# A change to a kernel

A Trainium2 kernel in Tile. Each change is traced through the code before it is run; then its result is given, and at the end why.

## The inputs

From the reference program:

~~~python
D_MODEL = 1024
BATCH = 1
SEQ = 128
DEPTH = 1
DEC_BATCH = 1
DEC_SEQ = 1024
PAST_LEN = 256
GRID_W = 64
N_HEADS_A = 4
HEAD_K = 128
HEAD_V = 128
D_A = N_HEADS_A * HEAD_V
CONV_K = 5
CHUNK = 64
N_GROUPS_B = 4
POOL_WINDOWS = (2, 4, 8, 16)
D_B = 512
GROUP_B = D_B // N_GROUPS_B
D_FF = 2816
N_MOD = 6
EPS = 1e-6
D_IN = 4 * D_A + 4 * N_HEADS_A + D_B + 2 * D_MODEL
kernel_name = "hybrid_deltanet_pool_diffusion_step"
_drawn_inputs = setup_inputs
def setup_inputs(seed: int = 0) -> dict:
    key = jax.random.key(seed)
    ks = jax.random.split(key, 24)
    f32 = jnp.float32
    def nrm(k, shape, scale):
        return jax.random.normal(k, shape, f32) * scale
    dt = jnp.exp(jax.random.uniform(ks[14], (DEPTH, 2, N_HEADS_A), f32, math.log(1e-3), math.log(1e-1)))
    return {
        'x_prompt': nrm(ks[0], (BATCH, SEQ, D_MODEL), 1.0),
        'x_sample': nrm(ks[1], (DEC_BATCH, DEC_SEQ, D_MODEL), 1.0),
        'state_delta': nrm(ks[2], (DEC_BATCH, DEPTH, 2, N_HEADS_A, HEAD_K, HEAD_V), HEAD_K ** -0.5),
        'c': nrm(ks[3], (DEC_BATCH, D_MODEL), 1.0),
        'c_ctx': nrm(ks[4], (D_MODEL,), 1.0),
        'w_mod': nrm(ks[5], (DEPTH, D_MODEL, N_MOD * D_MODEL), 0.5 * D_MODEL ** -0.5),
        'b_mod': nrm(ks[6], (DEPTH, N_MOD * D_MODEL), 0.01),
        'g_pre_mix': 1.0 + nrm(ks[7], (DEPTH, D_MODEL), 0.02),
        'g_post_mix': 1.0 + nrm(ks[8], (DEPTH, D_MODEL), 0.02),
        'g_pre_ffn': 1.0 + nrm(ks[9], (DEPTH, D_MODEL), 0.02),
        'g_post_ffn': 1.0 + nrm(ks[10], (DEPTH, D_MODEL), 0.02),
        'w_in': nrm(ks[11], (DEPTH, D_MODEL, D_IN), D_MODEL ** -0.5),
        'conv_w': nrm(ks[12], (DEPTH, CONV_K, 3 * D_A), CONV_K ** -0.5),
        'a_log': jnp.log(jax.random.uniform(ks[13], (DEPTH, 2, N_HEADS_A), f32, 1.0, 16.0)),
        'dt_bias': dt + jnp.log(-jnp.expm1(-dt)),
        'g_onorm': 1.0 + nrm(ks[15], (DEPTH, HEAD_V), 0.02),
        'w_a_proj': nrm(ks[16], (DEPTH, D_A, D_MODEL), D_A ** -0.5),
        'w_pool': nrm(ks[17], (DEPTH, N_GROUPS_B, GROUP_B, GROUP_B), GROUP_B ** -0.5),
        'pool_scale': 1.0 + nrm(ks[18], (DEPTH, D_B), 0.02),
        'w_b_proj': nrm(ks[19], (DEPTH, D_B, D_MODEL), D_B ** -0.5),
        'w_o': nrm(ks[20], (DEPTH, D_MODEL, D_MODEL), D_MODEL ** -0.5),
        'w_up': nrm(ks[21], (DEPTH, D_MODEL, 2 * D_FF), D_MODEL ** -0.5),
        'w_down': nrm(ks[22], (DEPTH, D_FF, D_MODEL), D_FF ** -0.5),
    }
def setup_inputs(seed=0):
    import zlib
    import numpy as np
    out = dict(_drawn_inputs(seed))
    spreads = {}
    factors = {'state_delta': 5.954,
     'b_mod': 2.935,
     'g_post_mix': 8.0,
     'g_pre_ffn': 22.248,
     'g_post_ffn': 32.565,
     'g_onorm': 37.376,
     'pool_scale': 25.844}
    for name, (base, spread) in spreads.items():
        noise = np.random.default_rng([zlib.crc32(name.encode()), seed]).standard_normal(out[name].shape)
        drawn = base * np.exp(spread * noise) if base else spread * noise
        out[name] = __import__('jax').numpy.asarray(drawn.astype(out[name].dtype))
    for name, factor in factors.items():
        out[name] = (out[name] * factor).astype(out[name].dtype)
    return out
~~~

## The kernel

This version passes the check below. Parts that the changes do not touch are left out, as marked.

~~~python
from collections import deque
from contextlib import ExitStack
import numpy as np
import concourse.bass as bass
import concourse.tile as tile
from concourse import mybir
from concourse._compat import with_exitstack
F32 = mybir.dt.float32
F32R = mybir.dt.float32r
AF = mybir.ActivationFunctionType
ALU = mybir.AluOpType
PSUM = bass.MemoryType.PSUM
DRAM = bass.MemoryType.DRAM
P = 128
D = 1024
T_CTX = 128
T_LAT = 1024
T = T_CTX + T_LAT
NT = T // P
CH = 384
NCH = T // CH
H = 4
NFF = 22
GRID_W = 64
GRID_H = T_LAT // GRID_W
WINDOWS = (2, 4, 8, 16)
# ... lines 27 to 32 stand in the diff
C_U, C_L, C_ONE = 0, P, 2 * P
def tokpos(t):
    return t if t < T_CTX else t + 2
def make_consts():
    i = np.arange(P)
    u = (i[:, None] <= i[None, :]).astype(np.float32)
    lo = (i[:, None] >= i[None, :]).astype(np.float32)
# ... lines 40 to 44 left out
    consts = np.concatenate([eye, u - eye, lo - eye, (u - 1) * big, (lo - 1) * big, sel], axis=1)
    sums = np.concatenate([u, lo, np.ones((P, P), np.float32)], axis=1)
    rc = np.zeros((4, T), np.float32)
# ... lines 48 to 50 left out
    for g, w in enumerate(WINDOWS):
# ... lines 52 to 61 left out
def hybrid_layer(ctx: ExitStack, tc: tile.TileContext, ins, outs, dbg=None):
    nc = tc.nc
    PE, DVE, ACT, POOL, SP = nc.tensor, nc.vector, nc.scalar, nc.gpsimd, nc.sync
    I = ins
    y_ctx, y_lat, new_state = outs
    const = ctx.enter_context(tc.tile_pool(name="const", bufs=1))
    slots = ctx.enter_context(tc.tile_pool(name="slots", bufs=33))
    wts = ctx.enter_context(tc.tile_pool(name="wts", bufs=2))
# ... lines 70 to 73 left out
    def slot(dtype=F32, name="s"):
        uid[0] += 1
        return slots.tile([P, SL], dtype, tag="s", name=f"{name}{uid[0]}")
    def small(shape, tag, bufs=4, dtype=F32):
        uid[0] += 1
        return tmp.tile(shape, dtype, tag=tag, bufs=bufs, name=f"{tag}{uid[0]}")
# ... lines 80 to 85 left out
    def v3(ap, a, b, o=0):
        return ap[:, o:o + a * b].rearrange("p (a b) -> p a b", b=b)
# ... lines 88 to 92 left out
    wstate = {"raw": 0, "split": 0, "used": 0}
    wraw, wsplit = {}, {}
    lo_eng = [DVE]
    def w_load():
# ... lines 97 to 101 left out
        t = wts.tile([P, 1024], F32, tag="raw", bufs=2, name=f"wraw{i}")
# ... lines 103 to 108 left out
        SP.dma_start(out=v, in_=src)
        wraw[i] = (t, n)
    def w_split():
        i = wstate["split"]
        if i >= len(wq):
            return
        while wstate["raw"] <= i:
            w_load()
        wstate["split"] += 1
        t, n = wraw.pop(i)
        hi = wts.tile([P, 1024], F32R, tag="hi", bufs=2, name=f"whi{i}")
        lo = wts.tile([P, 1024], F32R, tag="lo", bufs=2, name=f"wlo{i}")
        ACT.activation(out=hi[:, 0:n], in_=t[:, 0:n], func=AF.Copy)
        lo_eng[0].tensor_tensor(out=lo[:, 0:n], in0=t[:, 0:n], in1=hi[:, 0:n].bitcast(F32), op=ALU.subtract)
        wsplit[i] = (hi, lo)
    def w_get():
        i = wstate["used"]
        while wstate["split"] <= i:
            w_split()
        wstate["used"] += 1
        return wsplit.pop(i)
    def w_ahead():
        while wstate["split"] <= wstate["used"] and wstate["split"] < len(wq):
            w_split()
        while wstate["raw"] < wstate["split"] + 2 and wstate["raw"] < len(wq):
            w_load()
    def split(src, hi, lo):
        ACT.activation(out=hi, in_=src, func=AF.Copy)
        DVE.tensor_tensor(out=lo, in0=src, in1=hi.bitcast(F32), op=ALU.subtract)
    def split_scaled(src, scale, bias, hi, lo):
        n = src.shape[-1]
        ACT.activation(out=hi, in_=src, func=AF.Identity, scale=scale, bias=bias if bias is not None else 0.0)
        t = small([P, CH], "sp", 2)
        if bias is not None:
            DVE.tensor_scalar(out=t[:, 0:n], in0=src, scalar1=scale, scalar2=bias, op0=ALU.mult, op1=ALU.add)
        else:
            DVE.tensor_scalar(out=t[:, 0:n], in0=src, scalar1=scale, scalar2=None, op0=ALU.mult)
        POOL.tensor_tensor(out=lo, in0=t[:, 0:n], in1=hi.bitcast(F32), op=ALU.subtract)
    def sqrt_cols(x, n, inverse):
        s = small([P, 16], "rs1", 2)[:, 0:n]
# ... lines 149 to 152 left out
        DVE.reciprocal(out=r, in_=s)
        DVE.tensor_tensor(out=a, in0=r, in1=r, op=ALU.mult)
        DVE.tensor_tensor(out=a, in0=a, in1=x, op=ALU.mult)
        DVE.tensor_scalar(out=a, in0=a, scalar1=-0.5, scalar2=1.5, op0=ALU.mult, op1=ALU.add)
        DVE.tensor_tensor(out=y, in0=r, in1=a, op=ALU.mult)
# ... lines 158 to 164 left out
        DVE.tensor_scalar(out=x, in0=ss, scalar1=1.0 / D, scalar2=EPS, op0=ALU.mult, op1=ALU.add)
# ... lines 166 to 171 left out
        if dbg is not None and name in dbg:
            SP.dma_start(out=dbg[name], in_=src)
    with tc.manual_schedule():
        cst = const.tile([P, NCONST], F32, name="cst")
        ident = cst[:, C_ID:C_ID + P]
        SP.dma_start(out=cst, in_=I["consts"])
        crow = slot(name="crow")[0:16, 0:P]
        SP.dma_start(out=crow[0:8], in_=I["c_ctx"].rearrange("(k p) -> k p", p=P))
        SP.dma_start(out=crow[8:16], in_=I["c"][0].rearrange("(k p) -> k p", p=P))
# ... lines 181 to 196 left out
        SP.dma_start(out=crw, in_=I["conv_w"][0].rearrange("t (m p) -> (t m) p", p=P))
# ... lines 198 to 263 left out
        pt = psd("vt")
        PE.transpose(pt[:, 0:nvec], vrow[0:nvec], ident[0:nvec, 0:nvec])
        ACT.copy(out=vcol, in_=pt[:, 0:nvec])
        ccol = const.tile([P, 60], F32, name="ccol")
        pt = psd("ct")
        PE.transpose(pt[:, 0:60], crw, ident[0:60, 0:60])
        ACT.copy(out=ccol, in_=pt[:, 0:60])
        csil = slot(name="csil")[0:16, 0:P]
        ACT.activation(out=csil, in_=crow, func=AF.Silu)
        pt = psd("cs")
        PE.transpose(pt[:, 0:16], csil, ident[0:16, 0:16])
        cT = const.tile([P, 8, 32], F32, name="cT")
        POOL.memset(cT, 0.0)
        DVE.tensor_copy(out=cT[:, :, 0:2], in_=pt[:, 0:16].rearrange("p (c k) -> p k c", c=2))
        pad = [const.tile([P, 1158], F32, name=f"pad{i}") for i in range(2)]
        for t in pad:
            POOL.memset(t[:, 0:2], 0.0)
            POOL.memset(t[:, 130:132], 0.0)
            POOL.memset(t[:, 1156:1158], 0.0)
# ... lines 283 to 293 left out
        def mod_cols(v, part, out):
# ... lines 295 to 299 left out
            DVE.tensor_tensor(out=out, in0=pm[:, 0:16].rearrange("p (k c) -> p c k", c=2),
                              in1=bc_mid(b, 2), op=ALU.add)
        grow_d = dram.tile([4, D], F32, name="grow_d")
        def mod_rows(v, part, g_name, slot_i):
            ga, gb = slot(name="gra")[0:2, 0:D], slot(name="grb")[0:2, 0:D]
            SP.dma_start(out=ga, in_=I["b_mod"][0:1, v * D:(v + 1) * D].to_broadcast([2, D]))
            SP.dma_start(out=gb, in_=I[g_name].to_broadcast([2, D]))
            for n in range(2):
                pm = psd("modr")
                PE.matmul(pm[0:2, :], cst[:, C_SEL:C_SEL + 2], part[:, n * 512:(n + 1) * 512], start=True, stop=True)
                cs = slice(n * 512, (n + 1) * 512)
                DVE.tensor_tensor(out=ga[:, cs], in0=pm[0:2, :], in1=ga[:, cs], op=ALU.add)
                DVE.tensor_tensor(out=ga[:, cs], in0=ga[:, cs], in1=gb[:, cs], op=ALU.mult)
            SP.dma_start(out=grow_d[2 * slot_i:2 * slot_i + 2, :], in_=ga)
# ... lines 314 to 317 left out
        def make_A(A, gname):
            g = vcol[:, vpos[gname]:vpos[gname] + 8]
            DVE.tensor_scalar(out=A, in0=A, scalar1=1.0, scalar2=None, op0=ALU.add)
# ... lines 321 to 330 left out
        for v, tiles, out in ((1, wm1, A1), (0, wm0, B1)):
# ... lines 332 to 337 left out
        h_hi = [slot(F32R, "hh") for _ in range(8)]
        h_lo = [slot(F32R, "hl") for _ in range(8)]
        def norm_steps(c, xs, A, B, dst):
            for k in range(8):
# ... lines 342 to 344 left out
                hi, lo = dst(k)
                for a, b, cond in ([(0, P, 0), (P, CH, 1)] if c == 0 else [(0, CH, 1)]):
                    split_scaled(pt[:, a:b], A[:, cond, k:k + 1], B[:, cond, k:k + 1], hi[:, a:b], lo[:, a:b])
                yield
        def norm_chunk(c, xs, A, B, dst, fill=None):
            for _ in norm_steps(c, xs, A, B, dst):
                if fill:
                    fill(500)
        bg = deque()
        def flush_bg():
            while bg:
                bg.popleft()()
        def gemm(nk, act, evac, m=P, w=None, chunks=range(NCH)):
            hi, lo = w or w_get()
            for c in chunks:
                pt = psg()
                o = pt[0:m, 0:CH]
                for k in range(nk):
                    a_hi, a_lo = act(k, c)
                    wh, wl = hi[:, k * m:(k + 1) * m], lo[:, k * m:(k + 1) * m]
# ... lines 365 to 367 left out
                    if c == 0 and k == 1 and w is None:
                        w_ahead()
                    if bg:
                        bg.popleft()()
                    yield 490
                evac(c, o)
        def h_dst(c):
            cs = slice(c * CH, (c + 1) * CH)
            return lambda k: (h_hi[k][:, cs], h_lo[k][:, cs])
        def h_at(k, c):
            return h_hi[k][:, c * CH:(c + 1) * CH], h_lo[k][:, c * CH:(c + 1) * CH]
        def conv_task(dst, m):
            pb = pad[pad_i[0] % 2]
            pad_i[0] += 1
            def evac(c, o):
                if c == 0:
                    ACT.copy(out=pb[:, 2:130], in_=o[:, 0:128])
                    ACT.copy(out=pb[:, 132:388], in_=o[:, 128:384])
                else:
                    ACT.copy(out=pb[:, 4 + c * CH:4 + (c + 1) * CH], in_=o)
# ... lines 388 to 402 stand in the diff
        d_raw = {}
        def window_sum(q, x, y, n, w, pos, out):
            p = w // 2
            a, b = x, y
            v = 2
            while v <= w:
                r = w // 2 - v // 2
                s, e = p - r, p + n + r
                d = v // 4
                lo, hi = (s - 1, s) if v == 2 else (s - d, s + d)
                o = out if v == w else pos(b, s, e)
                q("tensor_tensor", out=o, in0=pos(a, lo, lo + e - s), in1=pos(a, hi, hi + e - s), op=ALU.add)
                a, b = b, a
                v *= 2
        def pool_group(g, u, eng, queue):
            w = WINDOWS[g]
            p = w // 2
            def q(f, **kw):
                queue.append(lambda: getattr(eng, f)(**kw))
# ... lines 422 to 425 left out
            SP.dma_start(out=rcb[:, 0:T], in_=I["rc"][g:g + 1].to_broadcast([P, T]))
            def pads(v, lo, hi):
                queue.append(lambda: eng.memset(lo, 0.0))
                queue.append(lambda: eng.memset(hi, 0.0))
# ... lines 430 to 433 left out
            for half in range(2):
                nr = GRID_H // 2
                a0 = T_CTX + half * nr * GRID_W
                va, vb = v3(t0, nr, LW), v3(t1, nr, LW)
                pads(va, va[:, :, 0:p], va[:, :, p + GRID_W:LW])
                q("tensor_copy", out=va[:, :, p:p + GRID_W], in_=v3(u, nr, GRID_W, a0))
                window_sum(q, va, vb, GRID_W, w, lambda t, a, b: t[:, :, a:b], v3(s, nr, GRID_W, a0))
            LH = GRID_H + w
            grid = v3(s, GRID_H, GRID_W, T_CTX)
            for half in range(2):
                ncol = GRID_W // 2
                va, vb = v3(t0, LH, ncol), v3(t1, LH, ncol)
                cs = slice(half * ncol, (half + 1) * ncol)
                pads(va, va[:, 0:p], va[:, p + GRID_H:LH])
                q("tensor_copy", out=va[:, p:p + GRID_H, :], in_=grid[:, :, cs])
                window_sum(q, va, vb, GRID_H, w, lambda t, a, b: t[:, a:b, :], grid[:, :, cs])
# ... lines 450 to 455 stand in the diff
            split(s[:, 0:T], hi[:, 0:T], lo[:, 0:T])
            d_act[g] = (hi, lo)
        def u_task(g):
            u = slot(name="u")
            def evac(c, o):
                ACT.copy(out=u[:, c * CH:(c + 1) * CH], in_=o)
            yield from gemm(8, h_at, evac)
            if g == 3:
                now = deque()
                pool_group(g, u, POOL, now)
                while now:
                    now.popleft()()
            else:
                pool_group(g, u, DVE, bg)
        abt = []
        def ab_task():
            abt.append(slot(name="ab"))
            abs_ = abt[0][0:16]
            def evac(c, o):
                ACT.copy(out=abs_[:, c * CH:(c + 1) * CH], in_=o)
# ... lines 476 to 478 left out
        def gate_prep(fill):
            pt = psd("abT")
            abs_ = abt.pop()[0:16]
# ... lines 482 to 485 left out
            SP.dma_start(out=dtb, in_=I["dt_bias"].rearrange("o d h -> o (d h)").to_broadcast([P, 8]))
            SP.dma_start(out=alg, in_=I["a_log"].rearrange("o d h -> o (d h)").to_broadcast([P, 8]))
# ... lines 488 to 494 left out
            xa, ax, e, s2, q, t1 = (slot(name="gp") for _ in range(6))
            xa, ax, e, s2, q, t1 = (t[:, 0:72] for t in (xa, ax, e, s2, q, t1))
            beta = col("beta")
            fill(1500)
            DVE.tensor_tensor(out=w3(xa), in0=ab[:, 0:8, :], in1=bc_last(dtb, NT), op=ALU.add)
            ACT.activation(out=w3(beta), in_=ab[:, 8:16, :], func=AF.Sigmoid)
            DVE.scalar_tensor_tensor(out=ax, in0=xa, scalar=-1.0, in1=xa, op0=ALU.mult, op1=ALU.max)
            ACT.activation(out=e, in_=ax, func=AF.Exp, scale=-1.0)
            DVE.tensor_scalar(out=t1, in0=e, scalar1=2.0, scalar2=None, op0=ALU.add)
# ... lines 504 to 508 left out
            for i in range(n_terms - 1, 0, -1):
                DVE.scalar_tensor_tensor(out=q, in0=q, scalar=1.0 / (2 * i + 1), in1=s2, op0=ALU.add, op1=ALU.mult)
            DVE.scalar_tensor_tensor(out=q, in0=q, scalar=1.0, in1=t1, op0=ALU.add, op1=ALU.mult)
            DVE.tensor_scalar(out=xa, in0=xa, scalar1=0.0, scalar2=None, op0=ALU.max)
            DVE.scalar_tensor_tensor(out=q, in0=q, scalar=2.0, in1=xa, op0=ALU.mult, op1=ALU.add)
# ... lines 514 to 516 left out
            fill(4000)
            pc = psd("gc")
            sums = slot(name="sums")
            SP.dma_start(out=sums[:, 0:3 * P], in_=I["sums"])
# ... lines 521 to 526 left out
            DVE.tensor_tensor(out=t1, in0=pc[:, 72:144], in1=gc, op=ALU.subtract)
            ACT.activation(out=col("egc"), in_=gc, func=AF.Exp)
            ACT.activation(out=col("edl"), in_=t1, func=AF.Exp)
            ACT.activation(out=col("egl"), in_=pc[:, 72:144], func=AF.Exp)
            DVE.tensor_scalar(out=col("negc"), in0=gcol["egc"], scalar1=-1.0, scalar2=None, op0=ALU.mult)
            fill(1500)
            pr = psd("gcT")
            PE.transpose(pr[0:72, 0:P], gc, ident)
# ... lines 535 to 540 stand in the diff
        mb_d = dram.tile([8, P, T], F32, name="mb_d")
        sg_d = dram.tile([8, P, T], F32, name="sg_d")
        xn_d = dram.tile([T, D], F32, name="xn_d")
        D_next = {}
        def decay(h):
            out = []
            for d in range(2):
                t = slot(name="D")
                o = (d * 4 + h) * NT
                SP.dma_start(
                    out=v3(t, NT, P),
# ... lines 552 to 554 left out
                POOL.tensor_tensor(out=v3(t, NT, P), in0=v3(t, NT, P), in1=bc_mid(cst[:, cm:cm + P], NT), op=ALU.add)
                out.append(t)
# ... lines 557 to 563 left out
        def delta_head(h, qC, kC, vC, fill, prev_final):
# ... lines 565 to 567 left out
            def gcs(name, d, c=None):
                o = (d * 4 + h) * NT
                return gcol[name][:, o:o + NT] if c is None else gcol[name][:, o + c:o + c + 1]
# ... lines 571 to 574 left out
            IN = D_next[h]
            ssk = small([P, 16], "ssk", 2)
            ssq = small([P, 16], "ssq", 2)
            kT, vT = slot(name="kT"), slot(name="vT")
            for c in range(NT):
                pt = psd("tr")
                PE.transpose(pt[:, 0:P], tk(kC, c), ident)
# ... lines 582 to 593 stand in the diff
            ske = small([P, 16], "ske", 2)[:, 0:NT]
            sqe = small([P, 16], "sqe", 2)[:, 0:NT]
            rk = small([P, 16], "rk", 2)[:, 0:NT]
            DVE.tensor_scalar(out=ske, in0=ssk[:, 0:NT], scalar1=EPS, scalar2=None, op0=ALU.add)
            DVE.tensor_scalar(out=sqe, in0=ssq[:, 0:NT], scalar1=EPS, scalar2=None, op0=ALU.add)
            DVE.reciprocal(out=rk, in_=ske)
            bp, bn, bl = [], [], []
            for d in range(2):
                b1 = small([P, 16], f"bp{d}", 2)[:, 0:NT]
                b2 = small([P, 16], f"bn{d}", 2)[:, 0:NT]
                b3 = small([P, 16], f"bl{d}", 2)[:, 0:NT]
                DVE.tensor_tensor(out=b1, in0=gcs("beta", d), in1=rk, op=ALU.mult)
                DVE.tensor_scalar(out=b2, in0=b1, scalar1=-1.0, scalar2=None, op0=ALU.mult)
                DVE.tensor_tensor(out=b3, in0=b1, in1=gcs("edl", d), op=ALU.mult)
                bp.append(b1)
                bn.append(b2)
                bl.append(b3)
            W = [slot(name="W") for _ in range(2)]
            for c in range(NT):
# ... lines 613 to 619 stand in the diff
                                             in1=IN[d][:, cs], op0=ALU.mult, op1=ALU.mult)
                for d in range(2):
                    DVE.tensor_tensor(out=IN[d][:, cs], in0=pt[:, P:2 * P], in1=IN[d][:, cs], op=ALU.mult)
            Wv = [v3(w, NT, P) for w in W]
            WD = slot(name="WD")
            WDv = WD[:, 0:2 * NT * 32].rearrange("p (d c s) -> p d c s", d=2, c=NT)
            for b in range(4):
                bs = slice(32 * b, 32 * b + 32)
                DVE.transpose(out=WDv[bs, 0], in_=Wv[0][bs, :, bs])
                ACT.copy(out=WDv[bs, 1], in_=Wv[1][bs, :, bs])
            for d in range(2):
                SP.dma_start(out=sw_d[d].rearrange("c b r s -> (b r) c s"), in_=WDv[:, d])
            WB, XB = slot(name="WB"), slot(name="XB")
            SP.dma_start(out=XB[0:72, 0:1024], in_=I["eye32"])
            SP.dma_start(out=WB[0:72, 0:1024], in_=sw_d.rearrange("d c b r s -> (d c b) (r s)"))
            nk = sqrt_cols(ske, NT, False)
            nq = sqrt_cols(sqe, NT, True)
# ... lines 637 to 643 stand in the diff
                POOL.memset(X[d][:, 0:T], 0.0)
            XT64 = slot(name="XT64")
            XT = v3(XT64, NT, 64)
            POOL.memset(XT64[:, 0:NT * 64], 0.0)
            wb = WB[0:72, 0:1024].rearrange("p (r s) -> p r s", s=32)
            xb = XB[0:72, 0:1024].rearrange("p (r c) -> p r c", c=32)
            tt = WD
            for s in range(31):
                n, m = 31 - s, s + 1
                o = tt[0:72, 0:n * m].rearrange("p (r c) -> p r c", c=m)
# ... lines 654 to 663 stand in the diff
            for b in range(4):
                bs = slice(32 * b, 32 * b + 32)
                SP.dma_start(out=Xv[1][bs, :, bs], in_=sx_d[1, :, b].rearrange("c r s -> r c s"))
# ... lines 667 to 675 stand in the diff
                DVE.transpose(out=Xv[0][bs, :, bs], in_=XDv[0][bs])
            for b in range(2):
                bs = slice(32 * b, 32 * b + 32)
                b2 = slice(64 + 32 * b, 96 + 32 * b)
                ACT.copy(out=XT[b2, :, bs], in_=XTbv[b2])
            fill(1000)
            l1a = psd("l1a")
            lv = v3(l1a, NT, 32)
            for c in range(NT):
                for p_, q_ in ((0, 1), (2, 3)):
                    pp, qq = slice(32 * p_, 32 * p_ + 32), slice(32 * q_, 32 * q_ + 32)
                    PE.matmul(lv[pp, c], Wv[1][qq, c, pp], XTbv[qq, c], start=True, stop=True,
                              tile_position=(32 * q_, 32 * p_))
# ... lines 689 to 696 stand in the diff
            lb, lc = v3(l1b, NT, 32), v3(l1c, NT, 32)
            for c in range(NT):
                for p_, q_ in ((0, 1), (2, 3)):
                    pp, qq = slice(32 * p_, 32 * p_ + 32), slice(32 * q_, 32 * q_ + 32)
                    PE.matmul(lb[qq, c], QTv[pp, c], Xv[1][pp, c, pp], start=True, stop=True,
                              tile_position=(32 * p_, 32 * q_))
                    PE.matmul(lb[pp, c], QTv[qq, c], Xv[0][qq, c, qq], start=True, stop=True,
                              tile_position=(32 * q_, 32 * p_))
                PE.matmul(lc[64:96, c], Xv[1][64:96, c, 64:96], QTv[64:96, c], start=True, stop=True,
                          tile_position=(64, 64))
                PE.matmul(lc[32:64, c], Xv[0][32:64, c, 32:64], QTv[32:64, c], start=True, stop=True,
                          tile_position=(32, 32))
            fill(1000)
            DVE.tensor_copy(out=XT[64:96, :, 32:64], in_=lc[64:96])
            ACT.copy(out=XT[32:64, :, 0:32], in_=lc[32:64])
            ACT.copy(out=Xv[1][32:64, :, 0:32], in_=lb[32:64])
            DVE.tensor_copy(out=Xv[0][64:96, :, 96:128], in_=lb[64:96])
            ACT.copy(out=Xv[1][96:128, :, 64:96], in_=lb[96:128])
# ... lines 715 to 722 stand in the diff
                for c in range(c0, c1):
                    PE.matmul(l2[lo_, c - c0], Wv[1][hi_, c, lo_], XT[hi_, c], start=True, stop=True,
                              tile_position=(64, 0))
                    PE.matmul(l2[hi_, c - c0], Wv[0][lo_, c, hi_], XT[lo_, c], start=True, stop=True,
                              tile_position=(0, 64))
                DVE.tensor_copy(out=Q2v[:, c0:c1], in_=l2[:, 0:c1 - c0])
                fill(800)
            for c0, c1 in parts:
                l2 = v3(psd("l2b"), 8, 64)
                for c in range(c0, c1):
                    PE.matmul(l2[hi_, c - c0], Q2v[lo_, c], Xv[1][lo_, c, lo_], start=True, stop=True,
                              tile_position=(0, 64))
                    PE.matmul(l2[lo_, c - c0], Q2v[hi_, c], Xv[0][hi_, c, hi_], start=True, stop=True,
                              tile_position=(64, 0))
                ACT.copy(out=Xv[1][hi_, c0:c1, lo_], in_=l2[hi_, 0:c1 - c0])
                DVE.tensor_copy(out=Xv[0][lo_, c0:c1, hi_], in_=l2[lo_, 0:c1 - c0])
                fill(800)
            if h == 0:
                for d in range(2):
                    dump(f"X{d}", X[d][:, 0:T])
                    dump(f"W{d}", W[d][:, 0:T])
                    dump(f"IN{d}", IN[d][:, 0:T])
                    dump(f"bp{d}", bp[d])
                dump("vT", vT[:, 0:T])
                dump("kT", kT[:, 0:T])
                dump("nk", nk)
                dump("nq", nq)
            oa = slot(name="oa")
            seen = set()
            S = [None, None]
            for d in range(2):
# ... lines 754 to 759 stand in the diff
                r, v1, v2 = [None] * 2, [None] * 2, [None] * 2
                def half(t, d):
                    return t[:, d * P:(d + 1) * P]
                p4 = None
                if not first:
                    p1, p4 = psd("p1"), psd("p4")
                    for d in range(2):
                        PE.matmul(half(p1, d), tk(kC, cc[d]), S[d], start=True, stop=True)
                    for d in range(2):
                        c = cc[d]
                        r[d] = small([P, P], "rr", 3)
                        DVE.scalar_tensor_tensor(out=r[d], in0=half(p1, d), scalar=gcs("negc", d, c),
# ... lines 772 to 780 stand in the diff
                    PE.matmul(half(p2, d), X[d][:, c * P:(c + 1) * P], r[d], start=True, stop=True)
# ... lines 782 to 793 stand in the diff
                        c = cc[d]
                        PE.matmul(half(p3, d), kT[:, c * P:(c + 1) * P], v2[d], start=True, stop=True)
                    for d in range(2):
                        if first:
                            so = small([P, P], "so", 1)
                            DVE.tensor_copy(out=so, in_=half(p3, d))
                            SP.dma_start(out=new_state[0, 0, d, h], in_=so)
                        else:
                            sn = small([P, P], "S", 4)
                            DVE.scalar_tensor_tensor(out=sn, in0=S[d], scalar=gcs("egl", d, cc[d]), in1=half(p3, d),
                                                     op0=ALU.mult, op1=ALU.add)
                            S[d] = sn
                p5 = psd("p5")
                for d in range(2):
# ... lines 808 to 835 stand in the diff
                ms = small([P, 16], "ms", 2)[:, 0:NT]
                DVE.tensor_tensor(out=ms, in0=nq, in1=nq, op=ALU.mult)
                DVE.tensor_tensor(out=ms, in0=ms, in1=sso[:, 0:NT], op=ALU.mult)
                DVE.tensor_scalar(out=ms, in0=ms, scalar1=1.0 / P, scalar2=EPS, op0=ALU.mult, op1=ALU.add)
                ro = sqrt_cols(ms, NT, True)
                DVE.tensor_tensor(out=ro, in0=ro, in1=nq, op=ALU.mult)
# ... lines 842 to 847 stand in the diff
                        t = 3 * c + i
# ... lines 849 to 856 stand in the diff
            for _ in g:
                pass
        qkvC = {}
        zC = {}
        def qkv_tasks(h):
            ts = [slot(name="qkv") for _ in range(3)]
            qkvC[h] = ts
            for j in range(3):
                yield from conv_task(ts[j], j * 4 + h)
        def z_task(h):
            z = slot(name="z")
            zC[h] = z
            def evac(c, o):
# ... lines 870 to 883 stand in the diff
                for c in range(NCH):
                    cs = slice(c * CH, (c + 1) * CH)
                    pt = psg()
                    wh, wl = hi[:, g * P:(g + 1) * P], lo[:, g * P:(g + 1) * P]
                    PE.matmul(pt[:, 0:CH], wh, dh[:, cs], start=True, stop=False)
                    PE.matmul(pt[:, 0:CH], wh, dl[:, cs], start=False, stop=False)
                    PE.matmul(pt[:, 0:CH], wl, dh[:, cs], start=False, stop=True)
                    split_scaled(pt[:, 0:CH], vc("pool_scale", g), None, yh[:, cs], yl[:, cs])
                    yield 490
        def yb_at(k, c):
            return yb_hi[k][:, c * CH:(c + 1) * CH], yb_lo[k][:, c * CH:(c + 1) * CH]
        def gb_task(m):
            sg = slot(name="sg")
            def evac1(c, o):
                ACT.activation(out=sg[:, c * CH:(c + 1) * CH], in_=o, func=AF.Sigmoid)
            def evac2(c, o):
                cs = slice(c * CH, (c + 1) * CH)
                DVE.tensor_tensor(out=sg[:, cs], in0=o, in1=sg[:, cs], op=ALU.mult)
            yield from gemm(8, h_at, evac1)
            yield from gemm(4, yb_at, evac2)
            SP.dma_start(out=mb_d[m], in_=sg[:, 0:T])
            dump(f"mb{m}", sg[:, 0:T])
        def ga_task(m):
            s = slot(name="sga")
            def evac(c, o):
                ACT.activation(out=s[:, c * CH:(c + 1) * CH], in_=o, func=AF.Sigmoid)
            yield from gemm(8, h_at, evac)
            SP.dma_start(out=sg_d[m], in_=s[:, 0:T])
        def mod_tasks():
            for i, v in enumerate((2, 4, 3, 5)):
# ... lines 914 to 929 left out
        def mark(name):
            done.add(name)
# ... lines 932 to 934 left out
        def gemm_stream():
# ... lines 936 to 943 left out
            for h in range(H):
                if h + 1 < H:
# ... lines 946 to 955 left out
        def fill(ns):
            debt[0] += ns
            while debt[0] > 0 and "end" not in done:
                if stopped[0] in done:
                    debt[0] = 0.0
                    return
                x = next(stream, None)
                if x is None:
                    break
                debt[0] -= x
        def until(name):
            while name not in done:
# ... lines 968 to 971 left out
        norm_chunk(1, xt[1], A1, B1, h_dst(1), fill)
        norm_chunk(2, xt[2], A1, B1, h_dst(2), fill)
        xt = None
        until("ab")
        gate_prep(fill)
        until("gb")
        decay(0)
        lo_eng[0] = POOL
        yb_hi = yb_lo = None
        final = iter(())
        for h in range(H):
# ... lines 983 to 1002 stand in the diff
        mh = [[None] * 3 for _ in range(NCH)]
        ml = [[None] * 3 for _ in range(NCH)]
        def pa_load(m):
            if m < 8:
                mb_t[m], sg_t[m] = slot(name="mbl"), slot(name="sgl")
                SP.dma_start(out=mb_t[m][:, 0:T], in_=mb_d[m])
                SP.dma_start(out=sg_t[m][:, 0:T], in_=sg_d[m])
        def pa_task(m):
            mb, sg = mb_t.pop(m), sg_t.pop(m)
            def evac(c, o):
                cs = slice(c * CH, (c + 1) * CH)
                ks = slice((m % 3) * CH, (m % 3 + 1) * CH)
                if m % 3 == 0:
                    mh[c][m // 3], ml[c][m // 3] = slot(F32R, "mh"), slot(F32R, "ml")
                DVE.tensor_tensor(out=sg[:, cs], in0=o, in1=sg[:, cs], op=ALU.mult)
                POOL.tensor_tensor(out=mb[:, cs], in0=sg[:, cs], in1=mb[:, cs], op=ALU.add)
                bg.append(lambda: split(mb[:, cs], mh[c][m // 3][:, ks], ml[c][m // 3][:, ks]))
            yield from gemm(4, ya_at, evac)
        lo_eng[0] = DVE
# ... lines 1022 to 1029 stand in the diff
        flush_bg()
        ya_hi = ya_lo = None
        G1 = []
        for cond in range(2):
            s = slot(name="G1")
            SP.dma_start(out=s[:, 0:D], in_=grow_d[cond:cond + 1, :].to_broadcast([P, D]))
            G1.append(s)
        h2h = [[None] * 3 for _ in range(NCH)]
        h2l = [[None] * 3 for _ in range(NCH)]
        og_t, xr_t = {}, {}
        def o_gemm(c):
            og = og_t[c] = [slot(name="og") for _ in range(3)]
            xr = xr_t[c] = [slot(name="xr") for _ in range(3)]
            for n in range(2):
                acc = [psg("o") if n == 0 else psd("o") for _ in range(3)]
                for kp in range(4):
                    whi, wlo = w_get()
                    for k2 in range(2):
                        k = 2 * kp + k2
                        wh, wl = whi[:, k2 * 512:(k2 + 1) * 512], wlo[:, k2 * 512:(k2 + 1) * 512]
                        for i in range(3):
                            o = (k % 3) * CH + i * P
# ... lines 1052 to 1058 left out
                ns = slice(n * 512, (n + 1) * 512)
                for i in range(3):
# ... lines 1061 to 1063 left out
                    if n == 0:
                        SP.dma_start(out=xr[i][:, 0:D], in_=x_src(t))
            mh[c] = ml[c] = None
        def o_norm(c):
            og, xr = og_t.pop(c), xr_t.pop(c)
            tc3 = slice(3 * c, 3 * c + 3)
            DVE.tensor_tensor(out=stat[:, 1, tc3], in0=stat[:, 4, tc3], in1=stat[:, 5, tc3], op=ALU.add)
            rs1 = rstd_cols(stat[:, 1, tc3], 3)
            for i in range(3):
                t = 3 * c + i
                DVE.scalar_tensor_tensor(out=og[i][:, 0:D], in0=og[i][:, 0:D], scalar=rs1[:, i:i + 1],
                                         in1=xr[i][:, 0:D], op0=ALU.mult, op1=ALU.add)
                SP.dma_start(out=xn_d[t * P:(t + 1) * P], in_=og[i][:, 0:D])
# ... lines 1077 to 1087 left out
            def dst(k):
                cs = slice((k % 3) * CH, (k % 3 + 1) * CH)
                return h2h[c][k // 3][:, cs], h2l[c][k // 3][:, cs]
            for _ in norm_steps(c, og, A2, B2, dst):
                yield 800
        def weave(main, other):
            for t in other:
                while t > 0:
                    x = next(main, None)
                    if x is None:
                        break
                    t -= x
            for _ in main:
# ... lines 1101 to 1104 left out
        def h2_at(k, c):
            cs = slice((k % 3) * CH, (k % 3 + 1) * CH)
            return h2h[c][k // 3][:, cs], h2l[c][k // 3][:, cs]
        acc_t = [None] * NT
        def up_tile(ff):
            sg = slot(name="sgu")
            fh, fl = slot(F32R, "fh"), slot(F32R, "fl")
            ff.append((fh, fl))
            def evac1(c, o):
                ACT.activation(out=sg[:, c * CH:(c + 1) * CH], in_=o, func=AF.Silu)
            def evac2(c, o):
                cs = slice(c * CH, (c + 1) * CH)
                DVE.tensor_tensor(out=sg[:, cs], in0=o, in1=sg[:, cs], op=ALU.mult)
                ACT.activation(out=fh[:, cs], in_=sg[:, cs], func=AF.Copy)
                POOL.tensor_tensor(out=fl[:, cs], in0=sg[:, cs], in1=fh[:, cs].bitcast(F32), op=ALU.subtract)
            return evac1, evac2
        def ffn_up(ff, late=None):
            for j in range(PH):
                e1, e2 = up_tile(ff)
                if late and j == 0:
# ... lines 1125 to 1127 left out
                    late()
# ... lines 1129 to 1134 left out
        def down(t, n, ff, wd):
            ns = slice(n * 512, (n + 1) * 512)
# ... lines 1137 to 1143 left out
            if acc_t[t] is None:
# ... lines 1145 to 1159 left out
        def fin_c(t):
            a, xr = acc_t[t], fin_x.pop(t)
            dst = y_ctx[0] if t == 0 else y_lat[0][(t - 1) * P:t * P]
            DVE.scalar_tensor_tensor(out=a[:, 0:D], in0=a[:, 0:D], scalar=fin_r.pop(t)[:, 0:1],
                                     in1=G2[0 if t == 0 else 1][:, 0:D], op0=ALU.mult, op1=ALU.mult)
            eng = POOL if t % 2 else DVE
# ... lines 1166 to 1203 left out
def kernel(**inputs):
# ... lines 1205 to 1213 left out
    for i, (shape, dtype) in enumerate(_OUTS):
        dt = mybir.dt.from_np(np.dtype(dtype))
        outs.append(nc.dram_tensor(f"out_{i}_dram", shape, dt, kind="ExternalOutput").ap())
# ... lines 1217 to 1220 left out
~~~

## The check

Each version is built for the chip and then run in the instruction-level simulator with its race detector on. The run must end, and the outputs must be finite and agree with the reference within bounds. A version can fail by a data race, a semaphore race, a deadlock, NaN or inf, wrong values, a read of memory that it has not written, or a refusal by the build. The simulator fills memory that was never written with NaN and refuses most reads of bytes that still belong to an earlier tile. Tile gives a tile its slot at its first write; tiles of one tag take their slots in the order in which the code first writes them, while other ready work may be reordered; a deadlock over slots is found when the kernel is built.

## Change 1, to the kernel above

~~~diff
--- before.py
+++ after.py
@@ -27,6 +27,7 @@
 SL = 1160
 EPS = 1e-6
 SCALE = 128.0 ** -0.5
+F_TR, F_GK, F_D1, F_SUB, F_D2, F_M, F_S1, F_S2, F_S3 = 500, 500, 5500, 850, 5500, 1000, 300, 600, 400
 OFF_QKV, OFF_Z, OFF_AB, OFF_U, OFF_GA, OFF_GB = 0, 1536, 2048, 2064, 2576, 3600
 C_ID, C_SU, C_SL, C_NU, C_NL, C_SEL = [P * i for i in range(6)]
 NCONST = C_SEL + 2
@@ -388,15 +389,23 @@
             yield from gemm(8, h_at, evac)
             w = [ccol[:, t * 12 + m:t * 12 + m + 1] for t in range(5)]
             n = 1154
+            ACT.activation(out=dst[:, 0:n], in_=pb[:, 0:n], func=AF.Copy, scale=w[0])
             def tap(t):
-                if t == 0:
-                    DVE.tensor_scalar(out=dst[:, 0:n], in0=pb[:, 0:n], scalar1=w[0], scalar2=None, op0=ALU.mult)
-                else:
-                    DVE.scalar_tensor_tensor(out=dst[:, 0:n], in0=pb[:, t:t + n], scalar=w[t], in1=dst[:, 0:n],
-                                             op0=ALU.mult, op1=ALU.add)
-            for t in range(5):
-                bg.append(lambda t=t: tap(t))
-            bg.append(lambda: ACT.activation(out=dst[:, 0:n], in_=dst[:, 0:n], func=AF.Silu))
+                DVE.scalar_tensor_tensor(out=dst[:, 0:n], in0=pb[:, t:t + n], scalar=w[t], in1=dst[:, 0:n],
+                                         op0=ALU.mult, op1=ALU.add)
+            def tap_pool(t):
+                x = slot(name="tap")
+                POOL.tensor_scalar(out=x[:, 0:n], in0=pb[:, t:t + n], scalar1=w[t], scalar2=None, op0=ALU.mult)
+                POOL.tensor_tensor(out=dst[:, 0:n], in0=dst[:, 0:n], in1=x[:, 0:n], op=ALU.add)
+            for t in range(1, 5):
+                bg.append(lambda t=t: (tap_pool if m < 4 and m else tap)(t))
+            bg.append(lambda: silus.append(dst) if m < 4 and m else
+                      ACT.activation(out=dst[:, 0:n], in_=dst[:, 0:n], func=AF.Silu))
+        silus = []
+        def silu_pending():
+            while silus:
+                t = silus.pop()
+                ACT.activation(out=t[:, 0:1154], in_=t[:, 0:1154], func=AF.Silu)
         yb_hi = [None] * 4
         yb_lo = [None] * 4
         d_act = {}
@@ -450,6 +459,8 @@
             q("tensor_tensor", out=s[:, 0:T], in0=s[:, 0:T], in1=rcb[:, 0:T], op=ALU.mult)
             q("tensor_tensor", out=s[:, 0:T], in0=s[:, 0:T], in1=u[:, 0:T], op=ALU.subtract)
             d_raw[g] = s
+            if eng is DVE:
+                queue.append(lambda: pool_split(g))
         def pool_split(g):
             s = d_raw.pop(g)
             hi, lo = slot(F32R, "dh"), slot(F32R, "dl")
@@ -535,6 +546,12 @@
             gr = slot(name="gr")
             DVE.tensor_copy(out=gr[0:72, 0:P], in_=pr[0:72, 0:P])
             SP.dma_start(out=gc_d, in_=gr[0:72, 0:P])
+        ya_hi, ya_lo = [None] * 4, [None] * 4
+        def ya_load(k):
+            s = slot(name="yr")
+            SP.dma_start(out=s[:, 0:T], in_=ya_d[k])
+            ya_hi[k], ya_lo[k] = slot(F32R, "yah"), slot(F32R, "yal")
+            bg.append(lambda: split(s[:, 0:T], ya_hi[k][:, 0:T], ya_lo[k][:, 0:T]))
         sw_d = dram.tile([2, NT, 4, 32, 32], F32, name="sw_d")
         sx_d = dram.tile([2, NT, 4, 32, 32], F32, name="sx_d")
         ya_d = dram.tile([H, P, T], F32, name="ya_d")
@@ -582,12 +599,12 @@
                 PE.transpose(pt[:, P:2 * P], tk(vC, c), ident)
                 PE.transpose(pt[:, 2 * P:3 * P], tk(qC, c), ident)
                 DVE.tensor_copy(out=kT[:, c * P:(c + 1) * P], in_=pt[:, 0:P])
-                DVE.tensor_copy(out=vT[:, c * P:(c + 1) * P], in_=pt[:, P:2 * P])
+                ACT.copy(out=vT[:, c * P:(c + 1) * P], in_=pt[:, P:2 * P])
                 j1 = small([P, P], "jk", 2)
                 ACT.activation(out=j1, in_=pt[:, 0:P], func=AF.Square, accum_out=ssk[:, c:c + 1])
                 j2 = small([P, P], "jk", 2)
                 ACT.activation(out=j2, in_=pt[:, 2 * P:3 * P], func=AF.Square, accum_out=ssq[:, c:c + 1])
-                fill(500)
+                fill(F_TR)
             if h == 0:
                 for d in range(2):
                     decay_exp(0, d)
@@ -613,7 +630,7 @@
                 pt = psd("gk")
                 PE.matmul(pt[:, 0:P], tk(kC, c), tk(kC, c), start=True, stop=True)
                 PE.matmul(pt[:, P:2 * P], tk(kC, c), tk(qC, c), start=True, stop=True)
-                fill(500)
+                fill(F_GK)
                 cs = slice(c * P, (c + 1) * P)
                 for d in range(2):
                     DVE.scalar_tensor_tensor(out=W[d][:, cs], in0=pt[:, 0:P], scalar=bn[d][:, c:c + 1],
@@ -637,7 +654,7 @@
             DVE.tensor_scalar(out=nq, in0=nq, scalar1=SCALE, scalar2=None, op0=ALU.mult)
             POOL.tensor_tensor(out=v3(vT, NT, P), in0=v3(vT, NT, P), in1=bc_last(nk, P), op=ALU.mult)
             next(prev_final, None)
-            fill(5500)
+            fill(F_D1)
             X = [slot(name="X") for _ in range(2)]
             Xv = [v3(x, NT, P) for x in X]
             for d in range(2):
@@ -654,10 +671,11 @@
                 DVE.tensor_tensor(out=o, in0=wb[:, s + 1:32, s:s + 1].to_broadcast([72, n, m]),
                                   in1=xb[:, s:s + 1, 0:m].to_broadcast([72, n, m]), op=ALU.mult)
                 DVE.tensor_tensor(out=xb[:, s + 1:32, 0:m], in0=xb[:, s + 1:32, 0:m], in1=o, op=ALU.add)
-                fill(500)
+                fill(F_SUB)
             SP.dma_start(out=sx_d.rearrange("d c b r s -> (d c b) (r s)"), in_=XB[0:72, 0:1024])
-            XD = [slot(name="XD") for _ in range(2)]
-            XDv = [v3(x, NT, 32) for x in XD]
+            XS = slot(name="XS")
+            XDv = [v3(XS, NT, 32, d * NT * 32) for d in range(2)]
+            XTbv, QTv = v3(XS, NT, 32, 2 * NT * 32), v3(XS, NT, 32, 3 * NT * 32)
             next(prev_final, None)
             for d in range(2):
                 SP.dma_start(out=XDv[d], in_=sx_d[d].rearrange("c b r s -> (b r) c s"))
@@ -667,9 +685,7 @@
             for b in range(2):
                 bs = slice(32 * b, 32 * b + 32)
                 SP.dma_start(out=XT[bs, :, bs], in_=sx_d[0, :, b].rearrange("c r s -> r c s"))
-            fill(5000)
-            XTb = slot(name="XTb")
-            XTbv = v3(XTb, NT, 32)
+            fill(F_D2)
             DVE.transpose(out=XTbv, in_=XDv[1])
             for b in range(4):
                 bs = slice(32 * b, 32 * b + 32)
@@ -689,8 +705,6 @@
                     PE.matmul(lv[qq, c], Wv[0][pp, c, qq], XDv[0][pp, c], start=True, stop=True,
                               tile_position=(32 * p_, 32 * q_))
             fill(500)
-            QT = slot(name="QT")
-            QTv = v3(QT, NT, 32)
             DVE.tensor_copy(out=QTv, in_=lv)
             fill(600)
             l1b, l1c = psd("l1b"), psd("l1c")
@@ -715,8 +729,7 @@
             DVE.tensor_copy(out=Xv[0][0:32, :, 32:64], in_=lb[0:32])
             fill(1000)
             lo_, hi_ = slice(0, 64), slice(64, 128)
-            Q2 = slot(name="Q2")
-            Q2v = v3(Q2, NT, 64)
+            Q2v = v3(XT64, NT, 64, NT * 64)
             parts = ((0, 5), (5, 9))
             for c0, c1 in parts:
                 l2 = v3(psd("l2a"), 8, 64)
@@ -754,6 +767,27 @@
                 S[d] = small([P, P], "S", 4)
                 SP.dma_start(out=S[d], in_=I["state_delta"][0, 0, d, h])
             sso = small([P, 16], "sso", 2)
+            late = []
+            def late_o():
+                while late:
+                    late.pop(0)()
+            def update_o(d, c, p4, p5):
+                o = oa[:, c * P:(c + 1) * P]
+                if c not in seen:
+                    if p4 is None:
+                        ACT.copy(out=o, in_=p5)
+                    else:
+                        ACT.activation(out=o, in_=p4, func=AF.Copy, scale=gcs("egc", d, c))
+                        DVE.tensor_tensor(out=o, in0=p5, in1=o, op=ALU.add)
+                else:
+                    DVE.tensor_tensor(out=o, in0=p5, in1=o, op=ALU.add)
+                    if p4 is not None:
+                        u = small([P, P], "ou", 2)
+                        ACT.activation(out=u, in_=p4, func=AF.Copy, scale=gcs("egc", d, c))
+                        POOL.tensor_tensor(out=o, in0=o, in1=u, op=ALU.add)
+                    j1 = small([P, P], "jk", 2)
+                    ACT.activation(out=j1, in_=o, func=AF.Square, accum_out=sso[:, c:c + 1])
+                seen.add(c)
             def step(cf, cb):
                 cc = (cf, cb)
                 first, last = cf == 0, cf == 8
@@ -772,9 +806,10 @@
                                                  in1=vT[:, c * P:(c + 1) * P], op0=ALU.mult, op1=ALU.add)
                     for d in range(2):
                         PE.matmul(half(p4, d), tk(qC, cc[d]), S[d], start=True, stop=True)
-                    fill(400)
+                    fill(F_S1)
                 else:
                     r = [vT[:, 0:P]] * 2
+                late_o()
                 p2 = psd("p2")
                 for d in range(2):
                     c = cc[d]
@@ -782,12 +817,12 @@
                 for d in range(2):
                     c = cc[d]
                     v1[d] = small([P, P], "v1", 3)
-                    v2[d] = small([P, P], "v2", 3)
+                    DVE.tensor_scalar(out=v1[d], in0=half(p2, d), scalar1=bp[d][:, c:c + 1], scalar2=None,
+                                      op0=ALU.mult)
                     if not last:
-                        DVE.tensor_scalar(out=v2[d], in0=half(p2, d), scalar1=bl[d][:, c:c + 1], scalar2=None,
-                                          op0=ALU.mult)
-                    ACT.activation(out=v1[d], in_=half(p2, d), func=AF.Copy, scale=bp[d][:, c:c + 1])
-                fill(600)
+                        v2[d] = small([P, P], "v2", 3)
+                        ACT.activation(out=v2[d], in_=half(p2, d), func=AF.Copy, scale=bl[d][:, c:c + 1])
+                fill(F_S2)
                 if not last:
                     p3 = psd("p3")
                     for d in range(2):
@@ -808,28 +843,19 @@
                     c = cc[d]
                     PE.matmul(half(p5, d), IN[d][:, c * P:(c + 1) * P], v1[d], start=True, stop=True)
                 for d in range(2):
-                    c = cc[d]
-                    o = oa[:, c * P:(c + 1) * P]
-                    done_c = c in seen
-                    if done_c:
-                        DVE.tensor_tensor(out=o, in0=half(p5, d), in1=o, op=ALU.add)
-                    else:
-                        ACT.copy(out=o, in_=half(p5, d))
-                    if not first:
-                        DVE.scalar_tensor_tensor(out=o, in0=half(p4, d), scalar=gcs("egc", d, c), in1=o,
-                                                 op0=ALU.mult, op1=ALU.add)
-                    if done_c:
-                        j1 = small([P, P], "jk", 2)
-                        ACT.activation(out=j1, in_=o, func=AF.Square, accum_out=sso[:, c:c + 1])
-                    seen.add(c)
-                fill(600)
+                    late.append(lambda d=d, c=cc[d], a=half(p4, d) if p4 is not None else None, b=half(p5, d):
+                                update_o(d, c, a, b))
+                fill(F_S3)
             step(0, 0)
             if h + 1 < H:
                 decay(h + 1)
             for t in range(8):
                 step(1 + t, 8 - t)
+                if h == H - 1 and t in (1, 3, 5):
+                    ya_load(t // 2)
                 if h + 1 < H and t in (2, 5):
                     decay_exp(h + 1, t // 4)
+            late_o()
             if h == 0:
                 dump("oa", oa[:, 0:T])
             def final():
@@ -842,6 +868,8 @@
                 POOL.tensor_tensor(out=v3(oa, NT, P), in0=v3(oa, NT, P), in1=bc_last(ro, P), op=ALU.mult)
                 yield
                 ya = slot(name="ya")
+                if h == H - 1:
+                    ya_hi[h], ya_lo[h] = slot(F32R, "yah"), slot(F32R, "yal")
                 for c in range(NCH):
                     pt = psd("oT")
                     for i in range(3):
@@ -849,8 +877,12 @@
                         PE.transpose(pt[:, i * P:(i + 1) * P], oa[:, t * P:(t + 1) * P], ident)
                     DVE.scalar_tensor_tensor(out=ya[:, c * CH:(c + 1) * CH], in0=pt[:, 0:CH], scalar=vc("g_onorm", 0),
                                              in1=zC[h][:, c * CH:(c + 1) * CH], op0=ALU.mult, op1=ALU.mult)
+                    if h == H - 1:
+                        cs = slice(c * CH, (c + 1) * CH)
+                        split(ya[:, cs], ya_hi[h][:, cs], ya_lo[h][:, cs])
                     fill(500)
-                SP.dma_start(out=ya_d[h], in_=ya[:, 0:T])
+                if h < H - 1:
+                    SP.dma_start(out=ya_d[h], in_=ya[:, 0:T])
                 dump(f"ya{h}", ya[:, 0:T])
             return final()
         def run(g):
@@ -870,14 +902,12 @@
                 ACT.activation(out=z[:, c * CH:(c + 1) * CH], in_=o, func=AF.Silu)
             yield from gemm(8, h_at, evac)
         def pool_proj():
-            flush_bg()
+            while len(d_act) < 3:
+                bg.popleft()()
             hi, lo = w_get()
             w_ahead()
-            PORD = (2, 1, 0, 3)
-            pool_split(PORD[0])
-            for i, g in enumerate(PORD):
-                if i < 3:
-                    pool_split(PORD[i + 1])
+            pool_split(3)
+            for g in (2, 1, 0, 3):
                 yh, yl = slot(F32R, "ybh"), slot(F32R, "ybl")
                 yb_hi[g], yb_lo[g] = yh, yl
                 dh, dl = d_act.pop(g)
@@ -983,20 +1013,13 @@
             if h:
                 until(f"qkv{h}")
             flush_bg()
+            silu_pending()
             final = delta_head(h, *qkvC.pop(h), fill, final)
             if h + 1 < H:
                 until(f"z{h}")
         until("z3")
         next(final)
         until("end")
-        ya_hi, ya_lo = [], []
-        def ya_load(k):
-            s = slot(name="yr")
-            SP.dma_start(out=s[:, 0:T], in_=ya_d[k])
-            hi, lo = slot(F32R, "yah"), slot(F32R, "yal")
-            split(s[:, 0:T], hi[:, 0:T], lo[:, 0:T])
-            ya_hi.append(hi)
-            ya_lo.append(lo)
         def ya_at(k, c):
             return ya_hi[k][:, c * CH:(c + 1) * CH], ya_lo[k][:, c * CH:(c + 1) * CH]
         mb_t, sg_t = {}, {}
@@ -1022,8 +1045,7 @@
         pa_load(0)
         pa_load(1)
         next(final, None)
-        for k in range(4):
-            ya_load(k)
+        flush_bg()
         for m in range(8):
             pa_load(m + 2)
             run(pa_task(m))
~~~

### Trace

1. The hunks in diff order.
 - Nine `F_*` constants are added, and all but `F_M` replace `fill` arguments. `F_SUB` goes from 500 to 850 and `F_D2` from 5000 to 5500.
 - `conv_task`: tap 0 moves to ACT and is issued at once. For `m` in 1..3 the taps go to POOL with a new slot `tap`, and the Silu is parked in `silus`.
 - `pool_group` queues `pool_split(g)` for DVE groups, and `pool_proj` pops only until `d_act` holds 3.
 - `ya_load` moves up, is called in head 3, and queues its split.
 - The `vT` copy goes to ACT.
 - `XD`, `XTb`, `QT` fold into slot `XS`, and `Q2` folds into `XT64`.
 - `step`: output work is deferred through `late`, v1 and v2 swap engines, and tag `ou` is new.
 - `final` splits head 3 directly. The tail calls `flush_bg` in place of the loads.

2. Packing. `SL` is 1160. NT*32 = 288, so `XDv` takes 0:288 and 288:576, `XTbv` 576:864 and `QTv` 864:1152. All four are disjoint and end at 1152 <= 1160. `Q2v` is `v3(XT64, NT, 64, NT * 64)`, columns 576:1152, while `XT` and its memset cover 0:576. Does every byte have a writer? `DVE.transpose(out=XTbv, in_=XDv[1])` fills all 128 partitions. `DVE.tensor_copy(out=QTv, in_=lv)` keeps its old source. Q2 gets chunks 0..4 and then 5..8 on both partition halves. Partition starts are unchanged, so the tile positions still match. No overlap and no hole.

3. Conv. For `m=0`: `ACT.activation(out=dst[:, 0:n], in_=pb[:, 0:n], func=AF.Copy, scale=w[0])` is traced after the last evac, then taps 1..4 and the Silu come from `bg`, in queue order. For `m=1`, the q of head 1, four `tap_pool` calls run. Each writes `x` and then adds it into `dst`, all operands in SBUF, so POOL's lack of PSUM access is respected. Then `silus.append(dst)`. Who applies the Silu before `qC` is read? `until(f"qkv{h}")`, `flush_bg()` and `silu_pending()` stand directly before `delta_head`. The flush runs any append still queued, and the pop makes each Silu happen once. Heads 2 and 3 follow the same path, and m=4..11 take the DVE path. Is `silus` bound in time? It is assigned when the outer body runs, and the generators run later.

4. Pad reuse. `pb` alternates between two tiles. Conv j's five items are queued at its end, and conv j+1 pops one per k step, 24 in all, before conv j+2 writes the same pad. Could backlog break this? The queue per conv shrinks from 6 to 5, while three `pool_split` items are added in total. The stream's order is left out, so the starting backlog cannot be counted. The printed lines show no overwrite.

5. Pool. `d_raw[g] = s` runs when `pool_group` is called, before the queued lambda. Groups 0, 1, 2 pass DVE itself, so `eng is DVE` holds and three splits sit in `bg`. Group 3 drains its own queue without a split, and `pool_split(3)` supplies it. Does `while len(d_act) < 3: bg.popleft()()` empty the deque? Splits already popped are in `d_act` and the rest are still queued, so it reaches 3. Slots: dh/dl now reach 8 plus 2 for yh/yl, 10 in all. The old loop ended with 8 yb plus one pair, also 10. The earlier phase, with group 0 working, holds four split slots where raw sums held two. That is +2, and the full count there needs unseen lines.

6. `late`. Step (0,0): `p4` is None, c = 0 for both. d=0 copies p5. d=1 finds 0 in `seen`, adds p5 and squares. Step (1,8): p1 and p4 are taken, then `late_o()` runs (0,0)'s outputs. Step (4,5) and then (5,4): chunk 5 was first written by d=1 as egc*p4 and then + p5; on the second visit o = p5+o, u = egc*p4, POOL adds, ACT squares. Algebra equals the old. The lambda binds d, c, a, b as defaults. The last outputs are traced by `late_o()` after the loop, before `final` reads `oa` and `sso`. `u` is SBUF, so POOL may read it.

7. PSUM lifetime. Is there room for the longer hold? At the fill between the p4 matmuls and `late_o`, the old p4 and p5 plus the new p1 and p4 exist; p1's readers are traced before that fill, so three are held through it and four at the peak. The bank counts of `psd` and `psg` are in left-out lines. `o_gemm` holds three `psd` tiles at once. The printed lines do not show a shortage. Within one bank, DVE writes v1 and ACT writes v2 from p2. The Trainium skill's PSUM page warns that two engines reading one bank at once collide; both read a tracked tile, whose same-bank accesses Tile serializes.

8. Early loads. `ya_load(t // 2)` at t = 1, 3, 5 gives k = 0, 1, 2. Is `ya_d[2]` written first? The generator of head 2 is advanced twice in head 3, before `F_D1` and before the `XDv` DMAs. The second advance runs through `SP.dma_start(out=ya_d[h], in_=ya[:, 0:T])`, as h=2 satisfies `h < H - 1`. The read of the DRAM tile comes later in the trace, and Tile waits for the writer. The Trainium skill's DMA page says the queue alone would not order the two, so the tracked dependency is what closes this.

9. Slots in head 3 at k=2. If h is still being read: h 16, qC/kC 2, z 1, IN 2, X 2, kT/vT 2, oa 1 = 26. Splits of k=0,1 add 4 and `yr` plus its pair adds 3: 33. A live `sga` would make 34. This needs the stream's gemms on `h` to be still running then. Remaining work during the heads is about 9 conv, 4 z and 8 ga gemms at 24*490 ns, near 247 us. Fills are near 66 us per head, about 261 us by t=5. The stream is near its end and its order and stops are unseen. If it has ended, 16 slots are free. The overrun is possible, not shown.

10. Tail. `ya_hi[3]` is written by `split(ya[:, cs], ...)` for c = 0, 1, 2 on `next(final, None)`, before `pa_task`. `flush_bg()` then forces any queued split of k = 0..2. `ya_at` finds all four lists filled. `fill` after "end" leaves its loop. All reads have writers.

11. Space. `ou` adds 2*512 B in `tmp`, while the number of slots stays 33. The total depends on left-out tiles and cannot be formed; growth is 1 KiB. `POOL.tensor_scalar` uses SBUF data and a [P,1] scalar in `ccol`. The Trainium skill does not name a bar against it.

12. Weighing. Values, initialisation and cross-engine ordering close on printed lines. What remains is slot or bank pressure: the 33-slot count in head 3, and p4/p5 held across a fill, either of which would appear as a deadlock at build. The riskiest new access is the read of `ya_d[2]` inside head 3, closed by the second `next(prev_final, None)`. The forecast is a pass, with a deadlock over slots as the chief alternative.

Verdict before the run: it passes the check (chance of passing: 68 in 100).

### Result

The version deadlocked.

~~~text
DeadlockException: Deadlock detected!
Tile wraw35_4569 (needed by I-4570, InstDMACopy from kernel.py::110) is waiting for a slot of tag 'raw' of pool 'wts' (bufs=2); all of that tag's slots are held by wraw33_3961, wraw34_4365.
Tile tap659_4557 (needed by I-4558, InstTensorScalarPtr from kernel.py::398) is waiting for a slot of tag 's' of pool 'slots' (bufs=33); all of that tag's slots are held by D459_3781, D460_3784, W621_4327, W622_4328, WB637_4442, WD636_4431, X655_4524, X656_4525, XB638_4443, XT64657_4528, hh49_261, hh50_262, hh51_263, hh52_264, hh53_265, hh54_266, hh55_267, hh56_268, hl57_269, hl58_270, hl59_271, hl60_272, hl61_273, hl62_274, hl63_275, hl64_276, kT582_4188, oa445_3744, qkv346_2850, qkv347_2851, qkv625_4344, vT583_4189, z430_3424.
If the tiles on a line above must be live at the same time, raise bufs= for their tag or give some of them another tag.
  line 1239, in kernel: with tile.TileContext(nc) as tc:
~~~

## Trying a fix

All 33 slots of tag `s` are held when `tap659` wants one, in the substitution loop of head 1: 16 `h`, q and k, `qkv625` (q of head 2), `kT`, `vT`, two `D`, `W`, `X`, then `WD`, `WB`, `XB`, `XT64`, and `oa445`, `z430` of head 0. POOL stops at the tap, likely so do the weight splits that free `wraw33` and `wraw34`, and the later DVE steps that would end `WD` and `WB`. The scratch of `tap_pool` set it off; four pieces of tag `sp` need no slot. `F_SUB` 850 repeats the slip: 31*850/490 is 53 stream steps, so the next `qkv` tile would be a 34th in this loop. The former fill values restore the proven placing. They leave `ga` work in head 3, where `ya_load(2)` at t=5 can reach 34; after `step(8, 1)` the operands of the steps are dead.

~~~diff
--- before.py
+++ after.py
@@ -28,5 +28,5 @@
 EPS = 1e-6
 SCALE = 128.0 ** -0.5
-F_TR, F_GK, F_D1, F_SUB, F_D2, F_M, F_S1, F_S2, F_S3 = 500, 500, 5500, 850, 5500, 1000, 300, 600, 400
+F_TR, F_GK, F_D1, F_SUB, F_D2, F_M, F_S1, F_S2, F_S3 = 500, 500, 5500, 500, 5000, 1000, 400, 600, 600
 OFF_QKV, OFF_Z, OFF_AB, OFF_U, OFF_GA, OFF_GB = 0, 1536, 2048, 2064, 2576, 3600
 C_ID, C_SU, C_SL, C_NU, C_NL, C_SEL = [P * i for i in range(6)]
@@ -395,7 +395,10 @@
                                          op0=ALU.mult, op1=ALU.add)
             def tap_pool(t):
-                x = slot(name="tap")
-                POOL.tensor_scalar(out=x[:, 0:n], in0=pb[:, t:t + n], scalar1=w[t], scalar2=None, op0=ALU.mult)
-                POOL.tensor_tensor(out=dst[:, 0:n], in0=dst[:, 0:n], in1=x[:, 0:n], op=ALU.add)
+                for a in range(0, n, CH):
+                    e = min(a + CH, n)
+                    x = small([P, CH], "sp", 2)
+                    POOL.tensor_scalar(out=x[:, 0:e - a], in0=pb[:, t + a:t + e], scalar1=w[t], scalar2=None,
+                                       op0=ALU.mult)
+                    POOL.tensor_tensor(out=dst[:, a:e], in0=dst[:, a:e], in1=x[:, 0:e - a], op=ALU.add)
             for t in range(1, 5):
                 bg.append(lambda t=t: (tap_pool if m < 4 and m else tap)(t))
@@ -852,6 +855,6 @@
             for t in range(8):
                 step(1 + t, 8 - t)
-                if h == H - 1 and t in (1, 3, 5):
-                    ya_load(t // 2)
+                if h == H - 1 and t in (1, 3, 7):
+                    ya_load(t // 3)
                 if h + 1 < H and t in (2, 5):
                     decay_exp(h + 1, t // 4)
~~~

The scratch reuses tag `sp` at its old shape, so space is unchanged, and each piece is read at once, so no wait forms a circle. With the former fills the stream stands where it stood in the passing version, and `XS` and `Q2v` use fewer slots. Head 3 reaches about 32 at `ya_load(1)` and fewer at `ya_load(2)`. The left-out stream order and a second fault in the deferred output remain the main risks; a pass is likelier. Chance of passing: 70 in 100.

The patched version passed the check.

The pass confirms that the patched set builds and gives right values in the simulator; it was not run on a chip. The patch cures the fault: `tap_pool` asks for no slot. It gives up four new fill values, the load of `ya_d[2]` at t=5 and two-instruction taps. The fills and the later load were not tested alone. "of head 1", the next `qkv` tile as "a 34th" and the 34 in head 3 rest on guesses at left-out lines.

## Why change 1 failed

The deciding rule is that a slot is taken at a tile's first write and kept until its last use, so 33 slots bound the live tiles wherever queued work is popped. It comes from the rules under The check and from the message. Before the change each tap wrote straight into `dst`, so a conv task needed a slot for its output only and no scratch on top.

On a chip. The build stops while the instructions are being ordered, so no program exists and nothing reaches a chip.

The trace in hindsight. Step 3 went wrong. It noted that `tap_pool` writes `x` and checked operands, order and the Silu, but never asked whether `x = slot(name="tap")` finds a free slot. Step 11 said "the number of slots stays 33", which is capacity, not demand.

Step 9 counted only head 3 at `ya_load`. The tiles live in the substitution loop of a middle head, with the previous head's `oa` and `z` among them, were never added up.

`fill(F_SUB)` also grew the loop's filling from 15500 to 26350, against 11760 for a gemm of 24 steps. Step 9's fills near 66 us per head include it, but no step weighed that growth against the slots held during the loop.

Step 12 named slot pressure but placed it in head 3. Step 9's overrun was not shown by the run. The patched version moves the third `ya_load` past that point and restores the fills, so its pass does not settle whether the overrun was real.

To carry over. When a change gives queued background work a new tile from a shared tag, add up that tag's live tiles where the queue is popped in the phase that holds the most of them, including the previous stage's unfinished tiles, and check that no release stands behind the new write.
